# A change to a kernel

A Trainium2 kernel in Tile. Each change is traced through the code before it is run; then its result is given, and at the end why.

## The inputs

From the reference program:

~~~python
D_MODEL = 1024
BATCH = 1
SEQ = 1024
DEPTH = 2
CTX_LEN = 256
GRID_W = 64
ROPE_THETA = 10000.0
EPS = 1e-6
BLOCK = 128
HEAD_DIM = 64
D_MIX = D_MODEL
MLA_HEADS = 4
MLA_NOPE = 64
MLA_ROPE = 32
MLA_V = 64
MLA_Q_RANK = 256
MLA_KV_RANK = 128
GQA_HEADS = 4
GQA_KV_HEADS = 2
SWA_HEADS = 4
SWA_KV_HEADS = 2
WINDOW = 128
SSD_HEADS = 4
SSD_HEAD_DIM = 64
SSD_GROUPS = 2
SSD_STATE = 128
SSD_CONV = 5
SSD_CHUNK = 128
SSD_INNER = SSD_HEADS * SSD_HEAD_DIM
SSD_CONV_DIM = SSD_INNER + 2 * SSD_GROUPS * SSD_STATE
A_WIDTHS = (MLA_Q_RANK, MLA_KV_RANK, MLA_ROPE, MLA_HEADS * MLA_V)
B_WIDTHS = (GQA_HEADS * HEAD_DIM, GQA_KV_HEADS * HEAD_DIM, GQA_KV_HEADS * HEAD_DIM, GQA_HEADS * HEAD_DIM)
C_WIDTHS = (SWA_HEADS * HEAD_DIM, SWA_KV_HEADS * HEAD_DIM, SWA_KV_HEADS * HEAD_DIM, SWA_HEADS * HEAD_DIM)
D_WIDTHS = (SSD_INNER, SSD_CONV_DIM, 2 * SSD_HEADS)
IN_WIDTHS = A_WIDTHS + B_WIDTHS + C_WIDTHS + D_WIDTHS
IN_COLS = sum(IN_WIDTHS)
~~~

The reference program's inputs, by name, type and shape:

~~~text
x: float32 [1, 1024, 1024]
c: float32 [1, 1024]
ctx: float32 [1, 256, 1024]
c_ctx: float32 [1024]
norm_w: float32 [2, 1024]
w_mod: float32 [2, 1024, 3072]
b_mod: float32 [2, 3072]
w_in: float32 [2, 1024, 3240]
mla_q_norm: float32 [2, 256]
mla_kv_norm: float32 [2, 128]
mla_w_q_up: float32 [2, 256, 384]
mla_w_kv_up: float32 [2, 128, 512]
gqa_q_norm: float32 [2, 64]
gqa_k_norm: float32 [2, 64]
swa_sink: float32 [2, 4]
ssd_conv_w: float32 [2, 5, 768]
ssd_conv_b: float32 [2, 768]
ssd_a_log: float32 [2, 2, 4]
ssd_dt_bias: float32 [2, 2, 4]
ssd_d: float32 [2, 4]
ssd_norm_w: float32 [2, 256]
w_out: float32 [2, 1024, 1024]
final_norm_w: float32 [1024]
~~~

## The kernel

This version passes the check below. Parts that the changes do not touch are left out, as marked.

~~~python
from contextlib import ExitStack
import numpy as np
import concourse.bass as bass
import concourse.tile as tile
from concourse import mybir
from concourse._compat import with_exitstack
F32 = mybir.dt.float32
F32R = mybir.dt.float32r
AF = mybir.ActivationFunctionType
ALU = mybir.AluOpType
AX = mybir.AxisListType
PSUM = bass.MemoryType.PSUM
DRAM = bass.MemoryType.DRAM
P = 128
DM = 1024
NCTX = 256
NLAT = 1024
NT = NCTX + NLAT
NTILE = NT // P
NSLOT = 36
LEAD = 2
ADD_V = 2
EPS = 1e-6
GROUPS = [(0, 256), (256, 512), (768, 512)]
MLA_SCALE = 96.0 ** -0.5
HEAD_SCALE = 0.125
PC_BMOD, PC_NW, PC_QN, PC_KVN, PC_CW, PC_CB, PC_SN, PC_N = 0, 24, 32, 34, 35, 65, 71, 73
PR_DTB, PR_AL, PR_SINK, PR_SKIP, PR_GQ, PR_GK, PR_N = 0, 8, 16, 20, 24, 88, 152
FM_CQ, FM_CKV, FM_KRDT, FM_GATE, FM_Z, FM_X, FM_B, FM_C, FM_N = 0, 2, 3, 4, 10, 12, 14, 16, 18
@with_exitstack
def hybrid_block(ctx, tc, x, ctxt, c_t, w_fm, w_tm, w_mod, b_gate, p_col, p_row, w_qu, w_kvu, w_out,
                 fnw, consts, rope_tm, rope_fm, out, dbg=None):
    nc = tc.nc
    DEPTH = w_fm.shape[0]
    cp = ctx.enter_context(tc.tile_pool(name="cp", bufs=1))
    sp = ctx.enter_context(tc.tile_pool(name="sp", bufs=1))
    tp = ctx.enter_context(tc.tile_pool(name="tp", bufs=1))
    dp = ctx.enter_context(tc.tile_pool(name="dp", bufs=1, space=DRAM))
    pp = ctx.enter_context(tc.tile_pool(name="pp", bufs=1, space=PSUM))
    mm = nc.tensor.matmul
    free_slots = list(range(NSLOT))
    class Slot:
        def __init__(self, shape, dt, name):
            assert free_slots, f"no slot left for {name}"
            self.i = free_slots.pop(0)
            self.t = sp.tile(shape, dt, tag=f"s{self.i}", name=name)
        def free(self):
            free_slots.append(self.i)
    class Tok:
        def __init__(self, cx, lat):
            self.cx, self.lat = cx, lat
        def __call__(self, lo, n, p0=0, p1=P):
            if lo < NCTX:
                return self.cx[p0:p1, lo:lo + n]
            return self.lat[p0:p1, lo - NCTX:lo - NCTX + n]
        def tile(self, t, p0=0, p1=P):
            return self(t * P, P, p0, p1)
    def toks(names, dt, with_ctx=True):
        out_, slots = [], []
        pack = None
        for i, nm in enumerate(names):
            if with_ctx and i % 4 == 0:
                pack = Slot([P, 4, NCTX], dt, nm + "_cx")
                slots.append(pack)
            lat = Slot([P, NLAT], dt, nm)
            slots.append(lat)
            out_.append(Tok(pack.t[:, i % 4, :] if with_ctx else None, lat.t))
        return out_, slots
    def free_all(slots):
        for s in slots:
            s.free()
    def small(shape, name, tag, bufs=2, dt=F32):
        return tp.tile(shape, dt, tag=tag, bufs=bufs, name=name)
    def ring(tag, bufs, cols):
        def f(shape=(P, cols), dt=F32, name=tag):
            return tp.tile(list(shape), dt, tag=tag, bufs=bufs, name=name)
        return f
    tm, ac, bg = ring("tm", 6, 512), ring("ac", 6, 512), ring("bg", 5, 1024)
    PS_BUFS = {"MX": 3, "S2": 2, "ACC": 1, "TR": 2}
    def ps(tag, name=None):
        return pp.tile([P, 512], F32, tag=tag, bufs=PS_BUFS[tag], name=name or f"ps_{tag}")
    def mm3(o, lh, ll, rh, rl, first, last):
        mm(o, lhsT=lh, rhs=rh, start=first, stop=False)
        mm(o, lhsT=ll, rhs=rh, start=False, stop=False)
        mm(o, lhsT=lh, rhs=rl, start=False, stop=last)
    def f32(ap):
        return ap.bitcast(F32)
    cst = cp.tile([P, 6 * P], F32, name="cst")
    nc.sync.dma_start(out=cst, in_=consts[:, 0:6 * P])
    ident, tri_u, tri_l, st_u, st_l, ones = [cst[:, i * P:(i + 1) * P] for i in range(6)]
    ident_r = cp.tile([P, P], F32R, name="ident_r")
    nc.vector.tensor_copy(ident_r, ident)
    mask_f = tm(name="mask_f")
    nc.sync.dma_start(out=mask_f[:, 0:384], in_=consts[:, 6 * P:])
    mask_r = cp.tile([P, 384], F32R, name="mask_r")
    nc.vector.tensor_copy(mask_r, mask_f[:, 0:384])
    mhalf = cp.tile([P, 16], F32, name="mhalf")
    nc.vector.memset(mhalf, -0.5)
    cs = cp.tile([P, 8, 32], F32, name="cs")
    nc.vector.memset(cs, 0.0)
    c_raw = small([P, 8, 2], "c_raw", "c_raw", 1)
    nc.sync.dma_start(out=c_raw, in_=c_t)
    c_th = small([P, 8, 2], "c_th", "c_th", 1)
    nc.scalar.activation(out=c_th, in_=c_raw, func=AF.Tanh, scale=0.5)
    nc.vector.scalar_tensor_tensor(out=c_th, in0=c_th, scalar=1.0, in1=c_raw, op0=ALU.add, op1=ALU.mult)
    nc.vector.tensor_scalar(out=cs[:, :, 0:2], in0=c_th, scalar1=0.5, scalar2=None, op0=ALU.mult)
    rtm = cp.tile([P, 8, 96], F32, name="rtm")
    rfm = cp.tile([P, NLAT], F32, name="rfm")
    cos_fm = rfm[64:96]
    sin_fm = rfm[96:128]
    d_qkv = [dp.tile([NT, 512], F32, name=f"d_qkv{i}") for i in range(2)]
    d_gate = [dp.tile([P, NT], F32, name=f"d_gate{i}") for i in range(8)]
    d_xbc = [dp.tile([P, NT], F32, name=f"d_xbc{i}") for i in range(6)]
    d_xbt = [dp.tile([P, NT], F32, name=f"d_xbt{i}") for i in range(4)]
    d_gr = [dp.tile([2, DM], F32, name=f"d_gr{i}") for i in range(DEPTH)]
    d_rs = [dp.tile([8, P], F32, name=f"d_rs{i}") for i in range(4)]
    n_unit = [0]
    d_x = dp.tile([NT, DM], F32, name="d_x")
    pcol, prow, modt = {}, {}, {}
    def load_params(L):
        pcol[L] = small([P, PC_N], "pcol", "pcol")
        nc.sync.dma_start(out=pcol[L], in_=p_col[L])
        prow[L] = small([P, PR_N], "prow", "prow")
        nc.sync.dma_start(out=prow[L], in_=p_row[L])
    def load_tok(t, src, with_ctx=True):
        if with_ctx:
            nc.sync.dma_start(out=t.cx, in_=src[:, 0:NCTX])
        nc.sync.dma_start(out=t.lat, in_=src[:, NCTX:NT])
    def mod_steps(L):
        st = {}
        def unit(k, n):
            w = bg(name="wm")
            nc.sync.dma_start(out=w, in_=w_mod[L, k * P:(k + 1) * P, n * 1024:(n + 1) * 1024])
            return [w[:, 0:512], w[:, 512:1024]]
        def step_a(k):
            if k == 0:
                st["a"] = ps("TR", name="ps_moda")
            w = unit(k, 0) + unit(k, 1)
            for j in range(4):
                mm(st["a"][32 * j:32 * j + 32, :], lhsT=cs[:, k, :], rhs=w[j], start=(k == 0), stop=(k == 7))
            if k == 7:
                row = tm(name="mrow")
                nc.scalar.copy(row, st["a"])
                pt_ = ps("TR", name="ps_modt")
                for b in range(4):
                    nc.tensor.transpose(pt_[:, b * P:(b + 1) * P], row[:, b * P:(b + 1) * P], ident)
# ... lines 147 to 158 left out
        def step_g(k):
            if k == 0:
                st["g"] = ps("TR", name="ps_modg")
            w = unit(k, 2)
            for j in range(2):
# ... lines 164 to 172 left out
    def split_w(src, name, n=1024):
        raw = bg((P, n), name=name + "_raw")
        nc.sync.dma_start(out=raw, in_=src)
        hi = Slot([P, n], F32R, name + "_hi")
        lo = Slot([P, n], F32R, name + "_lo")
        nc.scalar.copy(hi.t, raw)
        nc.vector.tensor_tensor(out=lo.t, in0=raw, in1=f32(hi.t), op=ALU.subtract)
        return hi, lo
    def fm_rms(srcs, nfeat, eps, groups, consumer):
        for (lo, n) in groups:
            nt = n // P
            pss = ps("TR", name="ps_ssq")
            sqs = []
            for s in srcs:
                q = tm(name="sq")
                nc.scalar.activation(out=q[:, :n], in_=s(lo, n), func=AF.Square)
                sqs.append(q)
            for t in range(nt):
                for i, q in enumerate(sqs):
                    mm(pss[:, t:t + 1], lhsT=q[:, t * P:(t + 1) * P], rhs=ones[:, 0:1],
                       start=(i == 0), stop=(i == len(sqs) - 1))
            rs = small([P, 4], "rs", "rs", 3)
            nc.vector.tensor_scalar(out=rs[:, :nt], in0=pss[:, :nt], scalar1=1.0 / nfeat, scalar2=eps,
# ... lines 196 to 198 left out
            nc.vector.tensor_tensor(out=dg[:, :n].rearrange("p (t q) -> p t q", q=P),
                                    in0=ident.unsqueeze(1).to_broadcast([P, nt, P]),
                                    in1=rs[:, :nt].unsqueeze(2).to_broadcast([P, nt, P]), op=ALU.mult)
            psb = ps("TR", name="ps_rbc")
            mm(psb[:, :n], lhsT=ones, rhs=dg[:, :n], start=True, stop=True)
            for i in range(len(srcs)):
                consumer(i, lo, n, psb[:, :n])
    def unit_rms(xt):
        ssq = small([P, 1], "ssq", "ssq", 4)
        junk = bg(name="junk")
        nc.scalar.activation(out=junk, in_=xt, func=AF.Square, accum_out=ssq)
        rs = small([P, 1], "xrs", "xrs", 4)
        nc.vector.tensor_scalar(out=rs, in0=ssq, scalar1=1.0 / DM, scalar2=EPS, op0=ALU.mult, op1=ALU.add)
        nc.gpsimd.tensor_tensor(out=rs, in0=rs, in1=mhalf[:, 0:1], op=ALU.pow)
        return rs
    def x_hat(xt):
        rs = unit_rms(xt)
        nc.vector.tensor_scalar(out=xt, in0=xt, scalar1=rs, scalar2=None, op0=ALU.mult)
    def alloc_ht():
        hh, s1 = toks([f"hh{k}" for k in range(8)], F32R)
        hl, s2 = toks([f"hl{k}" for k in range(8)], F32R)
        return hh, hl, s1 + s2
    def make_ht(L, xs, ht):
        a_mod, sh = modt[L]
        hh, hl, _ = ht
        for gi, (lo, n) in enumerate(GROUPS):
            s = 1 if gi == 0 else 0
            for k in range(8):
                pst = ps(["S2", "ACC", "MX"][k % 3], name="ps_xt")
                for t in range(n // P):
                    nc.tensor.transpose(pst[:, t * P:(t + 1) * P], xs[lo // P + t].t[:, k * P:(k + 1) * P], ident)
# ... lines 230 to 236 left out
            for t in range(n // P):
                xs[lo // P + t].free()
    class Ssd:
        def __init__(self, L, need_ctx):
            self.L, self.need_ctx, self.pr = L, need_ctx, prow[L]
        def decays(self, dt_raw):
            pr = self.pr
            pdt = ps("TR", name="ps_dt")
            for t in range(NTILE):
                nc.tensor.transpose(pdt[:, t * 8:t * 8 + 8], dt_raw.tile(t, 0, 8), ident[0:8, 0:8])
# ... lines 247 to 267 left out
            nc.vector.tensor_tensor(out=dta, in0=dt, in1=am.unsqueeze(1).to_broadcast(S80), op=ALU.mult)
            pcum = ps("TR", name="ps_cum")
            for i, tri in enumerate((tri_u, tri_l, ones)):
                mm(pcum[:, i * 80:i * 80 + 80], lhsT=tri, rhs=dta.rearrange("p t c -> p (t c)"), start=True, stop=True)
            for d in range(2):
# ... lines 273 to 281 left out
        def alloc_y(self):
            (self.y, self.y_slots) = toks(["yd0", "yd1"], F32, self.need_ctx)
        def steps(self, g):
            S = {}
# ... lines 286 to 288 left out
            def begin():
                S["pack"] = Slot([P, 4, NCTX], F32, "ssd_cx")
                S["pack2"] = Slot([P, 4, NCTX], F32, "st_cx")
                for i, nm in enumerate(("xt", "bt")):
                    S[nm + "_s"] = Slot([P, NLAT], F32, nm)
                    S[nm] = Tok(S["pack"].t[:, i, :], S[nm + "_s"].t)
                    load_tok(S[nm], d_xbt[2 * i + g])
                for d in range(2):
                    S["sts", d] = Slot([P, NLAT], F32, "st")
                    S["st", d] = Tok(S["pack2"].t[:, d, :], S["sts", d].t)
                    nc.gpsimd.memset(S["st", d].tile(order[d][0]), 0.0)
                ma = ac(name="ma")
# ... lines 301 to 304 left out
            def state(i):
                for d in range(2):
# ... lines 307 to 309 left out
                    nc.gpsimd.tensor_tensor(out=xw.rearrange("p (h e) -> p h e", h=2),
                                            in0=S["xt"].tile(t).rearrange("p (h e) -> p h e", h=2),
                                            in1=dec[:, t, c0:c0 + 2].unsqueeze(2).to_broadcast([P, 2, 64]), op=ALU.mult)
                    pst = ps("S2", name="ps_state")
                    mm(pst[:, 0:P], lhsT=S["bt"].tile(t), rhs=xw, start=True, stop=True)
                    s, sn = S["st", d].tile(t), S["st", d].tile(nx)
# ... lines 316 to 319 left out
            def middle():
                S["bt_s"].free()
                for i, nm in enumerate(("bf", "cf")):
                    S[nm + "_s"] = Slot([P, NLAT], F32, nm)
                    S[nm] = Tok(S["pack"].t[:, 2 + i, :], S[nm + "_s"].t)
                    load_tok(S[nm], d_xbc[2 + 2 * i + g], need_ctx)
            def chunk(t):
                tt = []
                t2 = bg((P, 2, 256), name="T")
                for d, tri in ((0, tri_u), (1, tri_l)):
                    w = t2[:, d, :]
                    nc.gpsimd.tensor_tensor(
                        out=w.rearrange("p (h q) -> p h q", h=2), in0=tri.unsqueeze(1).to_broadcast([P, 2, P]),
                        in1=dt[:, t, g * 4 + d * 2:g * 4 + d * 2 + 2].unsqueeze(2).to_broadcast([P, 2, P]), op=ALU.mult)
                    tt.append(w)
                pseg = ps("S2", name="ps_seg")
                for h in range(2):
                    q = slice(h * P, (h + 1) * P)
# ... lines 338 to 344 left out
                nc.vector.tensor_tensor(out=wm, in0=wm, in1=e, op=ALU.mult)
                pcb = ps("S2", name="ps_cb")
                mm(pcb[:, 0:P], lhsT=S["bf"].tile(t), rhs=S["cf"].tile(t), start=True, stop=True)
                nc.vector.tensor_tensor(out=wm.rearrange("p (h q) -> p h q", h=2),
                                        in0=pcb[:, 0:P].unsqueeze(1).to_broadcast([P, 2, P]),
                                        in1=wm.rearrange("p (h q) -> p h q", h=2), op=ALU.mult)
                py = ps("ACC", name="ps_y")
                xt = S["xt"].tile(t)
                for h in range(2):
                    mm(py[:, 256 + h * 64:256 + h * 64 + 64], lhsT=wm[:, h * P:(h + 1) * P], rhs=xt[:, h * 64:h * 64 + 64],
                       start=True, stop=True)
                for d in range(2):
                    mm(py[:, d * P:(d + 1) * P], lhsT=S["cf"].tile(t), rhs=S["st", d].tile(t), start=True, stop=True)
# ... lines 358 to 367 left out
                nc.vector.tensor_tensor(out=yy, in0=yy, in1=py[:, 256:384], op=ALU.add)
                pyt = ps("TR", name="ps_yt")
                nc.tensor.transpose(pyt[:, 0:P], yy, ident)
                nc.scalar.copy(self.y[g].tile(t), pyt[:, 0:P])
            def end():
                free_all([S[k] for k in ("pack", "pack2", "xt_s", "bf_s", "cf_s", ("sts", 0), ("sts", 1))])
            return ([begin] + [lambda i=i: state(i) for i in range(NTILE - 1)] + [middle]
                    + [lambda t=t: chunk(t) for t in range(0 if need_ctx else 2, NTILE)] + [end])
        def finish(self):
# ... lines 377 to 379 left out
            for i in range(2):
                load_tok(zs[i], d_gate[6 + i], need_ctx)
                for (lo, n) in groups:
                    nc.gpsimd.tensor_tensor(out=self.y[i](lo, n), in0=self.y[i](lo, n), in1=zs[i](lo, n), op=ALU.mult)
            free_all(slots)
            def cons(i, lo, n, rb):
                nc.vector.scalar_tensor_tensor(out=self.y[i](lo, n), in0=self.y[i](lo, n),
                                               scalar=pcol[L][:, PC_SN + i:PC_SN + i + 1], in1=rb,
                                               op0=ALU.mult, op1=ALU.mult)
            fm_rms(self.y, 256, 4 * EPS, groups, cons)
    def in_proj(L, ht, need_ctx, side, follow):
        hh, hl, ht_slots = ht
        res = {}
        LATG = GROUPS if need_ctx else GROUPS[1:]
        ssd = Ssd(L, need_ctx)
        lat_tok, lat_slots = toks(["krdt"], F32)
        krdt = lat_tok[0]
        pack = lat_slots[0].t
        def tok_in_pack(i, nm):
            s = Slot([P, NLAT], F32, nm)
            lat_slots.append(s)
            return Tok(pack[:, i, :], s.t)
        def ev_copy(key):
            def f(lo, n, p):
                nc.scalar.copy(res[key](lo, n), p)
            return f
        def ev_krdt(lo, n, p):
            nc.scalar.copy(krdt(lo, n, 0, 8), p[0:8, :])
            if lo < NCTX:
                nc.scalar.copy(krdt(lo, n, 64, 96), p[64:96, :])
            else:
                r = slice(lo - NCTX, lo - NCTX + n)
                a, b = tm(name="ka"), tm(name="kb")
                nc.vector.tensor_tensor(out=a[64:96, :n], in0=p[64:96, :], in1=cos_fm[:, r], op=ALU.mult)
                nc.vector.tensor_tensor(out=b[64:96, :n], in0=p[96:128, :], in1=sin_fm[:, r], op=ALU.mult)
                nc.vector.tensor_tensor(out=krdt(lo, n, 64, 96), in0=a[64:96, :n], in1=b[64:96, :n], op=ALU.add)
        def ev_gate(i):
            def f(lo, n, p):
                th = tm(name="th")
                nc.scalar.activation(out=th[:, :n], in_=p, func=AF.Tanh, scale=0.5)
                nc.vector.scalar_tensor_tensor(out=th[:, :n], in0=th[:, :n], scalar=1.0, in1=p, op0=ALU.add, op1=ALU.mult)
                nc.sync.dma_start(out=d_gate[i][:, lo:lo + n], in_=th[:, :n])
            return f
        def conv_prep(i, has_ctx):
            xl = Slot([P, NLAT + 4], F32, "xpad")
            xc = tm((P, NCTX + 4), name="xpadc") if has_ctx else None
            for t, n in ((xl.t, NLAT), (xc, NCTX)):
                if t is not None:
                    nc.gpsimd.memset(t[:, 0:2], 0.0)
                    nc.gpsimd.memset(t[:, n + 2:n + 4], 0.0)
            def f(lo, n, p):
                o = xc[:, 2:2 + n] if lo < NCTX else xl.t[:, 2 + lo - NCTX:2 + lo - NCTX + n]
                nc.scalar.copy(o, p)
            return (xl, xc), f
        def conv_fin(i, xp, has_ctx):
            xl, xc = xp
            w = halfw[:, i * 5:(i + 1) * 5]
            vl = Slot([P, NLAT], F32, "cv")
            parts = [(xl.t, vl.t, NLAT)]
            if has_ctx:
                parts.insert(0, (xc, tm((P, NCTX), name="cvc"), NCTX))
            for src, v, n in parts:
                nc.vector.tensor_scalar(out=v, in0=src[:, 0:n], scalar1=w[:, 0:1], scalar2=halfb[:, i:i + 1],
                                        op0=ALU.mult, op1=ALU.add)
                for j in range(1, 5):
                    nc.vector.scalar_tensor_tensor(out=v, in0=src[:, j:j + n], scalar=w[:, j:j + 1], in1=v,
                                                   op0=ALU.mult, op1=ALU.add)
            xl.free()
            for (lo, n) in (GROUPS if has_ctx else GROUPS[1:]):
                v = parts[0][1] if lo < NCTX else vl.t[:, lo - NCTX:lo - NCTX + n]
                th = tm(name="cth")
                nc.scalar.activation(out=th[:, :n], in_=v, func=AF.Tanh)
# ... lines 452 to 455 left out
                    pst = ps("S2", name="ps_sxt")
# ... lines 457 to 504 left out
        def run(n):
            for _ in range(n):
                if todo:
                    todo.pop(0)()
        def after_decays():
            ssd.decays(krdt)
        def start_ssd():
            ssd.alloc_y()
            for g in range(2):
                todo.extend(ssd.steps(g))
        def norm(keys, nfeat, groups, col):
            srcs = [res[k] for k in keys]
            def cons(i, lo, n, rb):
                nc.vector.scalar_tensor_tensor(out=srcs[i](lo, n), in0=srcs[i](lo, n), scalar=pcol[L][:, col + i:col + i + 1],
                                               in1=rb, op0=ALU.mult, op1=ALU.mult)
            fm_rms(srcs, nfeat, EPS, groups, cons)
# ... lines 521 to 527 left out
        def before_cq(k):
            def f():
                if k == 0:
                    run(1000)
                    ssd.finish()
                    res["ssd"] = ssd
                res["cq", k] = tok_in_pack(1 + k, f"cq{k}")
            return f
        def before_ckv():
            res["ckv"] = tok_in_pack(3, "ckv")
        for i in range(2):
            jobs.append(("fm", FM_CQ + i, LATG, ev_copy(("cq", i)), before_cq(i),
                         (lambda: norm([("cq", 0), ("cq", 1)], 256, LATG, PC_QN)) if i else None))
        jobs.append(("fm", FM_CKV, GROUPS, ev_copy("ckv"), before_ckv, lambda: norm(["ckv"], 128, GROUPS, PC_KVN)))
        for br in range(2):
            for half in range(2):
                jobs.append(("tm", (br, half), range(NTILE) if (need_ctx or half) else range(2, NTILE), None, None, None))
        jobs.append(("last", FM_GATE + 5, LATG, ev_gate(5), None, None))
        def fetch(j):
            if j[0] == "tm":
                br, half = j[1]
                return [split_w(w_tm[L, br, half, :, u, :], f"wtm{u}") for u in range(2)]
            return [split_w(w_fm[L, j[1]], "wfm")]
        nxt = fetch(jobs[0])
        for ji, j in enumerate(jobs):
            w, nxt = nxt, None
            if j[4] is not None:
                j[4]()
            if ji + 1 < len(jobs):
                nxt = fetch(jobs[ji + 1])
            if j[0] == "last":
# ... lines 559 to 561 left out
                while side:
                    side.pop(0)()
                res["krdt"], res["slots"] = krdt, lat_slots
                pieces = follow(res)
                pss = [ps("MX", name="ps_fm")[:, :n] for lo, n in j[2]]
                for k in range(8):
                    for p, (lo, n) in zip(pss, j[2]):
                        mm3(p, whi[:, k, :], wlo[:, k, :], hh[k](lo, n), hl[k](lo, n), k == 0, k == 7)
                    i0 = k + 1 + k // 4
                    free_all([ht_slots[i0], ht_slots[10 + i0]])
                    if k % 4 == 3:
                        free_all([ht_slots[5 * (k // 4)], ht_slots[10 + 5 * (k // 4)]])
                    if k >= 4:
                        pieces.pop(0)()
                for p, (lo, n) in zip(pss, j[2]):
                    j[3](lo, n, p)
                for f in pieces:
                    f()
            elif j[0] in ("fm", "conv"):
                hi, lo_ = w[0]
                whi = hi.t.rearrange("p (k c) -> p k c", c=P)
# ... lines 583 to 585 left out
                else:
                    ev = j[3]
                for gi, (lo, n) in enumerate(j[2]):
                    run(2)
                    p = ps("MX", name="ps_fm")[:, :n]
                    for k in range(8):
                        mm3(p, whi[:, k, :], wlo[:, k, :], hh[k](lo, n), hl[k](lo, n), k == 0, k == 7)
                    ev(lo, n, p)
                if j[0] == "conv":
                    conv_fin(j[3], xp, j[2][0][0] == 0)
                if side and ji >= 15:
                    side.pop(0)()
            else:
                whi = [u[0].t.rearrange("p (k c) -> p k c", c=256) for u in w]
                wlo = [u[1].t.rearrange("p (k c) -> p k c", c=256) for u in w]
                for ti, t in enumerate(j[2]):
                    p = ps("MX", name="ps_tm")[:, :256]
                    for k in range(8):
                        mm3(p, hh[k].tile(t), hl[k].tile(t), whi[k // 4][:, k % 4, :], wlo[k // 4][:, k % 4, :], k == 0, k == 7)
                    tm_tile(j[1][0], j[1][1], t, p)
                    if side and ti % 3 == 2:
                        side.pop(0)()
            for u in w:
                free_all(u)
            if j[5] is not None:
                j[5]()
        return res
    def attention(L, res, need_ctx, y, late):
        pr = prow[L]
        state = {}
        groups = GROUPS if need_ctx else GROUPS[1:]
        def ones_row(tok, row):
            for lo, n in ((0, NCTX), (NCTX, NLAT)):
                nc.vector.tensor_copy(tok(lo, n, row, row + 1), ones[row:row + 1, 0:1].to_broadcast([1, n]))
        def aux(op, names):
            op["aux"], slots = toks(names, F32)
            op["free"] += slots
            return op["aux"]
        def split(dst_hi, dst_lo, src, eng):
            nc.scalar.copy(dst_hi, src)
            eng.tensor_tensor(out=dst_lo, in0=src, in1=f32(dst_hi), op=ALU.subtract)
        def prep_a(op, pair):
            def begin():
                op["v"], op["gate"] = aux(op, ["va", "gate"])
# ... lines 630 to 639 left out
                ks, s = toks(["kh0", "kl0", "kh1", "kl1"], F32R)
                op["free"] += s
                op["k"] = [(ks[0], ks[1]), (ks[2], ks[3])]
                for h in range(2):
                    ones_row(op["k"][h][0], 96)
            def keys(lo, n):
                wkh, wkl = op["wk"]
                nh, nl = tm(dt=F32R, name="kvh"), tm(dt=F32R, name="kvl")
                split(nh[:, :n], nl[:, :n], res["ckv"](lo, n), nc.gpsimd)
                p = ps("TR", name="ps_k")
                mm3(p[:, :n], wkh[:, 0:P], wkl[:, 0:P], nh[:, :n], nl[:, :n], True, True)
                for h in range(2):
# ... lines 652 to 654 left out
                    nc.vector.tensor_tensor(out=kl(lo, n, 0, 64), in0=src, in1=f32(kh(lo, n, 0, 64)), op=ALU.subtract)
                    split(kh(lo, n, 64, 96), kl(lo, n, 64, 96), res["krdt"](lo, n, 64, 96), nc.gpsimd)
                p = ps("TR", name="ps_v")
                for t in range(n // P):
                    c = slice(t * P, (t + 1) * P)
                    mm3(p[:, c], nh[:, c], nl[:, c], wkh[:, P:256], wkl[:, P:256], True, True)
                nc.scalar.copy(op["v"](lo, n), p[:, :n])
            def alloc_q():
                qs, s = toks(["qh0", "ql0", "qh1", "ql1"], F32R, need_ctx)
                op["free"] += s
                op["q"] = [(qs[0], qs[1]), (qs[2], qs[3])]
            def queries(lo, n):
                wqh, wql = op["wq"]
                cq = []
                for k in range(2):
                    c_h, c_l = tm(dt=F32R, name="cqh"), tm(dt=F32R, name="cql")
                    split(c_h[:, :n], c_l[:, :n], res["cq", k](lo, n), nc.gpsimd)
                    cq.append((c_h, c_l))
                for h in range(2):
                    p = ps("TR", name="ps_q")
                    for k in range(2):
                        c = slice(k * 256 + h * P, k * 256 + h * P + P)
                        mm3(p[:, :n], wqh[:, c], wql[:, c], cq[k][0][:, :n], cq[k][1][:, :n], k == 0, k == 1)
                    qh, ql = op["q"][h]
                    f = tm(name="qf")
                    if lo < NCTX:
                        nc.scalar.copy(f[0:96, :n], p[0:96, :n])
                    else:
                        r = slice(lo - NCTX, lo - NCTX + n)
                        nc.scalar.copy(f[0:64, :n], p[0:64, :n])
                        b = tm(name="qb")
# ... lines 686 to 689 left out
            def end():
                if pair == 1:
                    free_all(res["slots"])
            op.update(kd=96, scale=MLA_SCALE, br=0, pair=pair, free=[])
            return ([begin] + [lambda g=g: keys(*g) for g in GROUPS] + [alloc_q]
                    + [lambda g=g: queries(*g) for g in groups] + [end])
        def prep_g(op, br, pair):
            dq = d_qkv[br - 1].rearrange("(t p) c -> p t c", p=P)
            def load(tok, c0, n, with_ctx):
                v = lambda a: a.rearrange("p (t c) -> p t c", c=P)[:, :, 0:n]
                if with_ctx:
                    nc.sync.dma_start(out=v(tok.cx), in_=dq[:, 0:2, c0:c0 + n])
                nc.sync.dma_start(out=v(tok.lat), in_=dq[:, 2:, c0:c0 + n])
            def begin():
                names = ["gate", "qt"] + (["kt", "vt"] if pair == 0 else [])
                t_, slots = toks(names, F32)
                op["gate"], op["qt"] = t_[0], t_[1]
                if pair == 0:
                    state["kt"], state["vt"] = t_[2], t_[3]
                    load(t_[2], 256, P, True)
                    load(t_[3], 384, P, True)
                    state["late"] = [slots[0]] + slots[3:]
                    op["free"] += [slots[1]]
                else:
                    op["free"] += slots[0:2] + state["late"]
                op["qslot"] = slots[2]
                load(op["qt"], pair * P, P, need_ctx)
                load_tok(op["gate"], d_gate[br * 2 + pair], need_ctx)
                op["v"] = state["vt"]
                ks, s = toks(["kk", "k1"], F32R)
                op["free"] += s
                op["k"] = [tuple(ks)]
                ones_row(ks[1], 64)
            def keys(lo, n):
                kk, k1 = op["k"][0]
                p = ps("TR", name="ps_kt")
                for t in range(n // P):
                    nc.tensor.transpose(p[0:64, t * P:(t + 1) * P],
                                        state["kt"].tile(lo // P + t)[:, pair * 64:pair * 64 + 64], ident)
                nc.scalar.copy(kk(lo, n, 0, 64), p[0:64, :n])
                nc.scalar.copy(k1(lo, n, 0, 64), p[0:64, :n])
                nc.vector.tensor_tensor(out=kk(lo, n, 64, 128), in0=p[0:64, :n], in1=f32(kk(lo, n, 0, 64)), op=ALU.subtract)
            def alloc_q():
                qs, s = toks(["qq0", "ql0", "qq1", "ql1"], F32R, need_ctx)
                op["free"] += s
                op["q"] = [(qs[0], qs[1]), (qs[2], qs[3])]
            def queries(lo, n):
                p = ps("TR", name="ps_qt")
                for t in range(n // P):
                    nc.tensor.transpose(p[:, t * P:(t + 1) * P], op["qt"].tile(lo // P + t), ident)
                for h in range(2):
                    qq, ql = op["q"][h]
                    src = p[h * 64:h * 64 + 64, :n]
                    nc.scalar.copy(qq(lo, n, 0, 64), src)
                    nc.scalar.copy(qq(lo, n, 64, 128), src)
                    nc.vector.tensor_tensor(out=ql(lo, n, 0, 64), in0=src, in1=f32(qq(lo, n, 0, 64)), op=ALU.subtract)
            op.update(kd=64, scale=HEAD_SCALE, br=br, pair=pair, free=[])
            return ([begin] + [lambda g=g: keys(*g) for g in GROUPS] + [alloc_q]
                    + [lambda g=g: queries(*g) for g in groups] + [lambda: op["qslot"].free()])
        def maxima(op, gi):
            lo, n = GROUPS[gi]
            nt = n // P
            br, kd = op["br"], op["kd"]
            npc = 1 if gi == 0 else (3 if br < 2 else 2)
            st = {}
            def scored(h, parts, dst):
                qh = op["q"][h][0]
                kh = op["k"][h][0] if br == 0 else op["k"][0][0]
                p = ps("MX", name="ps_s")
                w = parts[0][2]
                for u, (t, k0, w, mo) in enumerate(parts):
                    o = p[:, u * w:(u + 1) * w]
                    mm(o, lhsT=qh(lo + t * P, P, 0, kd), rhs=kh(k0, w, 0, kd), start=True, stop=mo is None)
                    if mo is not None:
                        mm(o, lhsT=ident_r, rhs=mask_r[:, mo:mo + w], start=False, stop=True)
                nu = len(parts)
                nc.vector.tensor_reduce(out=dst, in_=p[:, :nu * w].rearrange("p (u k) -> p u k", u=nu), axis=AX.X, op=ALU.max)
            def begin():
                st["mp"] = small([P, 2, 4, 3], "mp", "mp", 2)
            def ctx_part(h, t2):
                scored(h, [(t2 + u, 0, NCTX, None) for u in range(2)], st["mp"][:, h, t2:t2 + 2, 0])
            def lat_part(h, t, c):
                if br < 2:
                    scored(h, [(t, NCTX + c * 512, 512, None)], st["mp"][:, h, t, 1 + c:2 + c])
                else:
                    i = lo // P + t
                    j0, j1 = max(2, i - 1), min(NTILE - 1, i + 1)
                    scored(h, [(t, j0 * P, (j1 - j0 + 1) * P, (j0 - i + 1) * P)], st["mp"][:, h, t, 1:2])
            def end():
                mt = small([P, 8], "mt", "mt", 2)
                mv = mt[:, 0:2 * nt].rearrange("p (h t) -> p h t", h=2)
                nc.vector.tensor_reduce(out=mv, in_=st["mp"][:, :, 0:nt, 0:npc], axis=AX.X, op=ALU.max)
                if br == 2:
                    p0 = op["pair"] * 2
                    nc.vector.tensor_tensor(out=mv, in0=mv, in1=sink8[:, p0:p0 + 2].unsqueeze(2).to_broadcast([P, 2, nt]), op=ALU.max)
                pm = ps("TR", name="ps_m")
                nc.tensor.transpose(pm[0:2 * nt, 0:P], mt[:, :2 * nt], ident)
                ng = tm((8, P), F32R, name="ng")
                nc.scalar.activation(out=ng[0:2 * nt, :], in_=pm[0:2 * nt, 0:P], func=AF.Copy, scale=-1.0)
                for h in range(2):
                    nc.sync.dma_start(out=f32(op["q"][h][1](lo, n, kd, kd + 1)), in_=f32(ng[h * nt:(h + 1) * nt, :]))
                if br == 2:
                    es = ac(name="es")
                    for h in range(2):
                        r = slice(32 * h, 32 * h + 1)
                        hd = op["pair"] * 2 + h
                        nc.sync.dma_start(out=es[r, :n], in_=f32(ng[h * nt:(h + 1) * nt, :]))
                        nc.scalar.activation(out=es[r, :n], in_=es[r, :n], func=AF.Exp, scale=HEAD_SCALE,
                                             bias=pr[r, PR_SINK + hd:PR_SINK + hd + 1])
                    op["es", gi] = es
            r = [begin]
            for h in range(2):
                r += [lambda h=h, t=t: ctx_part(h, t) for t in range(0, nt, 2)]
                if gi > 0:
                    r += [lambda h=h, t=t, c=c: lat_part(h, t, c) for t in range(nt) for c in range(2 if br < 2 else 1)]
            return r + [end]
        def key_blocks(br, gi):
            lo, n = GROUPS[gi]
            if gi == 0:
                return [(kb, 0, n, None) for kb in range(2)]
            if br < 2:
                return [(kb, 0, n, None) for kb in range(NTILE)]
            r = [(kb, 0, n, None) for kb in range(2)]
            i0, i1 = lo // P, (lo + n) // P - 1
            for j in range(max(2, i0 - 1), min(NTILE - 1, i1 + 1) + 1):
                a, b = max(i0, j - 1), min(i1, j + 1)
                r.append((j, (a - i0) * P, (b - a + 1) * P, (a - j + 1) * P))
            return r
        def main(op, gi, pieces):
            lo, n = GROUPS[gi]
            nt = n // P
            br, kd = op["br"], op["kd"]
            acc = ps("ACC", name="ps_acc")
            sums = [None, None]
            blocks = key_blocks(br, gi)
            def scores(bi):
                kb, c0, w, mo = blocks[bi]
                k = lambda tok, rows: tok.tile(kb, 0, rows)
                pts = bg((P, 2, 512), name="P")
                pts = [pts[:, 0, :], pts[:, 1, :]]
                for h in range(2):
                    st = ps("S2", name="ps_st")[:, :w]
                    q0, q1 = op["q"][h]
                    q = lambda tok, rows: tok(lo + c0, w, 0, rows)
# ... lines 834 to 838 left out
                    else:
                        k0, k1 = op["k"][0]
                        mm(st, lhsT=k(k0, 128), rhs=q(q0, 128), start=True, stop=False)
                        if mo is not None:
                            mm(st, lhsT=ident_r, rhs=mask_r[:, mo:mo + w], start=False, stop=False)
                        mm(st, lhsT=k(k1, 65), rhs=q(q1, 65), start=False, stop=True)
                    nc.scalar.activation(out=pts[h][:, :w], in_=st, func=AF.Exp, scale=op["scale"])
                return pts
            def values(bi, pts):
                kb, c0, w, mo = blocks[bi]
                for h in range(2):
                    v0 = h * 64 if br == 0 else op["pair"] * 64
                    mm(acc[h * 64:h * 64 + 64, c0:c0 + w], lhsT=op["v"].tile(kb)[:, v0:v0 + 64], rhs=pts[h][:, :w],
                       start=(bi == 0), stop=(bi == len(blocks) - 1))
                for h in range(2):
                    if bi == 0:
                        sums[h] = pts[h]
                    elif bi == 1:
                        s = ac(name="ac")
                        nc.gpsimd.tensor_tensor(out=s[:, :n], in0=sums[h][:, :n], in1=pts[h][:, :n], op=ALU.add)
# ... lines 859 to 861 left out
                        eng = nc.vector if bi % 3 == ADD_V else nc.gpsimd
                        eng.tensor_tensor(out=s[:, c0:c0 + w], in0=s[:, c0:c0 + w], in1=pts[h][:, :w], op=ALU.add)
            prev = None
            total, done = len(pieces), 0
            for bi in range(len(blocks)):
                cur = scores(bi)
                if prev is not None:
                    values(bi - 1, prev)
                prev = cur
                want = min(total, -(-total * (bi + 1) // max(1, len(blocks) - LEAD)))
                while done < want:
                    pieces[done]()
                    done += 1
            values(len(blocks) - 1, prev)
            if br == 2:
                for h in range(2):
                    r = slice(32 * h, 32 * h + 1)
                    nc.vector.tensor_tensor(out=sums[h][r, :n], in0=sums[h][r, :n], in1=op["es", gi][r, :n], op=ALU.add)
            o = tm(name="o")
            nc.scalar.copy(o[:, :n], acc[:, :n])
            ss = small([P, 8], "asum", "asum", 2)
            for h in range(2):
                pss = ps("TR", name="ps_sum")
                for t in range(nt):
                    nc.tensor.transpose(pss[:, t * P:(t + 1) * P], sums[h][:, t * P:(t + 1) * P], ident)
                for t in range(nt):
                    junk = tm((P, P), name="junk")
                    nc.scalar.activation(out=junk, in_=pss[:, t * P:(t + 1) * P], func=AF.Copy, scale=2.0,
                                         accum_out=ss[:, h * nt + t:h * nt + t + 1])
            nc.vector.reciprocal(out=ss[:, :2 * nt], in_=ss[:, :2 * nt])
            pr_ = ps("TR", name="ps_rt")
            nc.tensor.transpose(pr_[0:2 * nt, 0:P], ss[:, :2 * nt], ident)
            row = tm((8, P), name="rrow")
            nc.scalar.copy(row[0:2 * nt, :], pr_[0:2 * nt, 0:P])
            dr = d_rs[n_unit[0] % 4]
            n_unit[0] += 1
            nc.sync.dma_start(out=dr[0:2 * nt, :], in_=row[0:2 * nt, :])
            rb = tm(name="rb")
            for h in range(2):
                nc.sync.dma_start(out=rb[h * 64:h * 64 + 64, :n],
                                  in_=dr[h * nt:(h + 1) * nt, :].rearrange("t q -> (t q)").unsqueeze(0).to_broadcast([64, n]))
            nc.gpsimd.tensor_tensor(out=o[:, :n], in0=o[:, :n], in1=op["gate"](lo, n), op=ALU.mult)
            nc.vector.tensor_tensor(out=y[br * 2 + op["pair"]](lo, n), in0=rb[:, :n], in1=o[:, :n], op=ALU.mult)
        sink8 = small([P, 4], "sink8", "sink8", 2)
        nc.vector.tensor_scalar(out=sink8, in0=pr[:, PR_SINK:PR_SINK + 4], scalar1=8.0, scalar2=None, op0=ALU.mult)
        units = [(br, pair, gi) for br in range(3) for pair in range(2) for gi in range(0 if need_ctx else 1, 3)]
        ops = {}
        def prep(u):
            br, pair, gi = u
            r = []
            if (br, pair) not in ops:
                op = ops[br, pair] = {}
                r = prep_a(op, pair) if br == 0 else prep_g(op, br, pair)
            return r + maxima(ops[br, pair], gi)
        yield prep(units[0])
        y_slots = []
        for i, u in enumerate(units):
            pieces = prep(units[i + 1]) if i + 1 < len(units) else []
            br, pair, gi = u
            if br * 2 + pair not in y:
                if need_ctx and br * 2 + pair == 0:
                    pk = Slot([P, 4, NCTX], F32, "y_cx")
                    y_slots.append(pk)
                if need_ctx and br == 2:
                    pk = res["ssd"].y_slots[0]
                s = Slot([P, NLAT], F32, f"y{br}{pair}")
                y_slots.append(s)
                y[br * 2 + pair] = Tok(pk.t[:, br * 2 + pair - (2 if br == 2 else 0), :] if need_ctx else None, s.t)
            if (br, pair) == (2, 1):
                pieces = pieces + [late] * 4
            main(ops[br, pair], gi, pieces)
            if gi == 2:
                free_all(ops[br, pair]["free"])
        yield y_slots
    def out_proj(L, y, need_ctx, wo):
        last = L == DEPTH - 1
        while len(wo) < 8:
            wo.append(split_w(w_out[L, len(wo)], "wo"))
        gb = {}
        for s in ([1, 0] if need_ctx else [0]):
            gb[s] = [ac(name="gb") for _ in range(2)]
            for j in range(2):
                nc.sync.dma_start(out=gb[s][j], in_=d_gr[L][s:s + 1, j * 512:(j + 1) * 512].to_broadcast([P, 512]))
        if last:
            fw = Slot([P, DM], F32, "fw")
            nc.sync.dma_start(out=fw.t, in_=fnw.to_broadcast([P, DM]))
        xs = {}
        def prep(t):
            c = slice(t * P, (t + 1) * P)
            yh, yl = bg((P, 8, P), F32R, name="yh"), bg((P, 8, P), F32R, name="yl")
            for k in range(8):
                nc.scalar.copy(yh[:, k, :], y[k].tile(t))
                nc.vector.tensor_tensor(out=yl[:, k, :], in0=y[k].tile(t), in1=f32(yh[:, k, :]), op=ALU.subtract)
            xt = Slot([P, DM], F32, "xres")
            if L == 0:
                src = ctxt[c, :] if t < 2 else x[t * P - NCTX:(t + 1) * P - NCTX, :]
            else:
                src = d_x[c, :]
            nc.sync.dma_start(out=xt.t, in_=src)
            return yh, yl, xt
        ts = list(range(0 if need_ctx else 2, NTILE))
        nxt = prep(ts[0])
        for t in ts:
            c = slice(t * P, (t + 1) * P)
            yh, yl, xt = nxt
            g = gb[1 if t < 2 else 0]
            if t + 1 < NTILE:
                nxt = prep(t + 1)
            for j in range(2):
                p = ps("S2", name="ps_o")
                js = slice(j * 512, (j + 1) * 512)
                for k in range(8):
                    mm3(p, yh[:, k, :], yl[:, k, :], wo[k][0].t[:, js], wo[k][1].t[:, js], k == 0, k == 7)
                d = tm(name="dl")
                nc.vector.tensor_tensor(out=d, in0=p, in1=g[j], op=ALU.mult)
                nc.gpsimd.tensor_tensor(out=xt.t[:, js], in0=xt.t[:, js], in1=d, op=ALU.add)
            if not last:
                if t >= 2:
                    nc.sync.dma_start(out=d_x[c, :], in_=xt.t)
                x_hat(xt.t)
                xs[t] = xt
            else:
                rs = unit_rms(xt.t)
                nc.vector.scalar_tensor_tensor(out=xt.t, in0=xt.t, scalar=rs, in1=fw.t, op0=ALU.mult, op1=ALU.mult)
                nc.sync.dma_start(out=out[t * P - NCTX:(t + 1) * P - NCTX, :], in_=xt.t)
                xt.free()
        for w in wo:
            free_all(w)
        if last:
            fw.free()
        return xs
    load_params(0)
    xs = {}
    def first_x(ts):
        for t in ts:
            xs[t] = Slot([P, DM], F32, "x0")
            nc.sync.dma_start(out=xs[t].t, in_=ctxt[t * P:(t + 1) * P, :] if t < 2 else x[t * P - NCTX:(t + 1) * P - NCTX, :])
            x_hat(xs[t].t)
    mod_a, mod_g = mod_steps(0)
# ... lines 1001 to 1006 left out
    for L in range(DEPTH):
        need_ctx = L < DEPTH - 1
# ... lines 1009 to 1017 left out
        y, wo, gen = {}, [], []
        def late():
            if len(wo) < 8 and len(free_slots) >= 2:
                wo.append(split_w(w_out[L, len(wo)], "wo"))
        def follow(res):
            for i in range(2):
                y[6 + i] = res["ssd"].y[i]
            gen.append(attention(L, res, need_ctx, y, late))
            return next(gen[0])
        res = in_proj(L, ht, need_ctx, side, follow)
        y_slots = next(gen[0])
        xs = out_proj(L, y, need_ctx, wo)
        free_all(y_slots + res["ssd"].y_slots)
_INS = ["x", "ctxt", "c_t", "w_fm", "w_tm", "w_mod", "b_gate", "p_col", "p_row", "w_qu", "w_kvu", "w_out",
        "fnw", "consts", "rope_tm", "rope_fm"]
_OUTS = [((NLAT, DM), "float32")]
def _rope_tables(rot_dim):
    f = np.float32
    rows = NLAT // 64
    row = np.repeat(np.arange(rows, dtype=f), 64)
    col = np.tile(np.arange(64, dtype=f), rows)
    nf = rot_dim // 4
    inv = f(10000.0) ** (-np.arange(nf, dtype=f) / f(nf))
    ang = np.concatenate([row[:, None] * inv, col[:, None] * inv], axis=-1).astype(f)
    return np.cos(ang), np.sin(ang)
def layout(x, c, ctx, c_ctx, norm_w, w_mod, b_mod, w_in, mla_q_norm, mla_kv_norm, mla_w_q_up, mla_w_kv_up,
           gqa_q_norm, gqa_k_norm, swa_sink, ssd_conv_w, ssd_conv_b, ssd_a_log, ssd_dt_bias, ssd_d, ssd_norm_w,
           w_out, final_norm_w):
    A = lambda a: np.asarray(a)
    f = np.float32
    L = norm_w.shape[0]
# ... lines 1049 to 1088 left out
def kernel(**inputs):
# ... lines 1090 to 1095 left out
    for name in _INS:
        a = data[name]
        arrays[f"in_{name}_dram"] = a
        args.append(nc.dram_tensor(f"in_{name}_dram", a.shape, mybir.dt.from_np(a.dtype), kind="ExternalInput").ap())
    for i, (shape, dtype) in enumerate(_OUTS):
        dt = mybir.dt.from_np(np.dtype(dtype))
        args.append(nc.dram_tensor(f"out_{i}_dram", shape, dt, kind="ExternalOutput").ap())
# ... lines 1103 to 1107 left out
~~~

## The check

Each version is built for the chip and then run in the instruction-level simulator with its race detector on. The run must end, and the outputs must be finite and agree with the reference within bounds. A version can fail by a data race, a semaphore race, a deadlock, NaN or inf, wrong values, a read of memory that it has not written, or a refusal by the build. The simulator fills memory that was never written with NaN and refuses most reads of bytes that still belong to an earlier tile. Tile gives a tile its slot at its first write; tiles of one tag take their slots in the order in which the code first writes them, while other ready work may be reordered; a deadlock over slots is found when the kernel is built.

## Change 1, to the kernel above

~~~diff
--- before.py
+++ after.py
@@ -76,7 +76,7 @@
             return tp.tile(list(shape), dt, tag=tag, bufs=bufs, name=name)
         return f
     tm, ac, bg = ring("tm", 6, 512), ring("ac", 6, 512), ring("bg", 5, 1024)
-    PS_BUFS = {"MX": 3, "S2": 2, "ACC": 1, "TR": 2}
+    PS_BUFS = {"MX": 4, "S2": 2, "ACC": 1, "TR": 1}
     def ps(tag, name=None):
         return pp.tile([P, 512], F32, tag=tag, bufs=PS_BUFS[tag], name=name or f"ps_{tag}")
     def mm3(o, lh, ll, rh, rl, first, last):
~~~

### Trace

1. The diff has one hunk, the `PS_BUFS` line. Tag "MX" goes from 3 to 4 slots and tag "TR" from 2 to 1. "S2" stays at 2 and "ACC" at 1. No shape, index, semaphore or operand changes. Each tile is `[P, 512]` F32.

2. Space: 512 × 4 B = 2 KiB per partition, one bank each. Before, 3+2+1+2 = 8 banks; after, 4+2+1+1 = 8. The Trainium skill's PSUM page gives 8 banks per partition, so the sum fits exactly and space gives no refusal.

3. MX with 4: `pss = [ps("MX", name="ps_fm")[:, :n] for lo, n in j[2]]` holds at most 3 tiles (GROUPS has 3). A fourth slot only loosens waits. `ps(["S2", "ACC", "MX"][k % 3])` is likewise unharmed. Closed.

4. TR with 1: does any TR tile stay open while a later TR tile is first written? Short uses first. In `main`, `ps_sum` for h=0 gets its transposes, then the `junk` activations read it; h=1 follows, then `ps_rt`, which is copied to `row`. In `maxima.end`, `ps_m` is read by the `ng` activation. In GQA `keys` and `queries`, each call takes one TR tile and reads it before returning. In `fm_rms`, `ps_ssq` is read into `rs` before `ps_rbc` is written, and the consumer reads `ps_rbc` before the next group. All of these need only one slot at a time.

5. The long use: `step_a` does `if k == 0: st["a"] = ps("TR", name="ps_moda")`, accumulates with `start=(k == 0), stop=(k == 7)`, and reads it only at k=7 by `nc.scalar.copy(row, st["a"])`. `step_g` opens `st["g"] = ps("TR", ...)` in the same way; its readout is left out. Either tile therefore owns the only TR bank across eight separate calls.

6. `pt_` at k=7 is written after the copy of `st["a"]` into `row`, so that pair alone works with one slot.

7. Where are the eight calls made? `in_proj` pops `side` one step at a time: `if side and ji >= 15: side.pop(0)()`, then in tm jobs at `ti % 3 == 2`, and finally `while side`. The building of `side` is in left-out lines (1009-1017); the step names and these popping sites are all that is printed. The job list's start is also left out. FM_N = 18 includes gate 5, which is the "last" job, leaving 17 fm/conv jobs if each feature block has one. CQ 0, CQ 1 and CKV are appended last, thus at ji = 14, 15, 16.

8. Trip ji = 15 (CQ 1): evacuations finish, then `side.pop(0)()` makes a k=0 step and takes the TR bank. Next, `j[5]()` runs `norm([("cq", 0), ("cq", 1)], ...)`, which enters `fm_rms` and writes `ps_ssq`, tag TR. With two slots it took the second one. Now it must wait until the modulation tile is released, which needs steps k=1 to 7 and the readout.
Trip ji = 16 makes step k=1 and then the CKV norm, again TR. A tm job of 10 tiles pops at ti = 2, 5, 8, so k=7 comes in the second tm job, well after both norms.

9. Can the scheduler run k=1 to 7 and the readout ahead of the norm? The k=7 readout of `step_a` goes to `row = tm(name="mrow")`, and tag "tm" has 6 slots first written in code order. In layer 0, LATG has three groups, so the CQ norm writes 3 × 2 = 6 `sq` tiles. Each is released only after its matmul into `ps_ssq`, which is the blocked write. The norm's `dg`, also a "tm" tile, is written from `rs`, which is read from `ps_ssq`, so `mrow`, later still in tag order, cannot get a slot. Cycle: `ps_ssq` waits for the `ps_moda` release, that waits for the copy into `mrow`, `mrow` waits in tag order behind the norm's `dg`, and `dg` waits for `ps_ssq`.

10. If `step_g` comes first in `side`, its readout destination is unseen, so this closing edge is not shown for it. Even if its bank were freed, a following `step_a(0)` would open a TR tile among the tm jobs, before `maxima` and `keys` need it. By then `while side` has drained before `follow(res)`. The escape would need the scheduler to hoist all of steps 1 to 7, with their ordered `bg` loads behind the `split_w` raws, above the blocked norm.

11. Races and stale reads: slot handover is still ordered by the tile releases, so a smaller count adds waits and no unordered access. Values are unaffected if it completes.

12. Ranking: the one serious fault is the modulation accumulator holding the single TR bank across `fm_rms`, met first at the CQ norm of layer 0 as a slot cycle when the kernel is built. The remaining doubt is the left-out composition of `side`. A deadlock is forecast.

Verdict before the run: it deadlocks (chance of passing: 4 in 100).

### Result

The version deadlocked.

~~~text
DeadlockException: Deadlock detected!
Tile kh1_5128 (needed by I-5133, InstTensorCopy from kernel.py::619) is waiting for a slot of tag 's11' of pool 'sp' (bufs=1); all of that tag's slots are held by hh0_289.
Tile kh0_cx_5811 (needed by I-5830, InstTensorCopy from kernel.py::625) is waiting for a slot of tag 's17' of pool 'sp' (bufs=1); all of that tag's slots are held by hh5_295.
Tile kh0_5812 (needed by I-5817, InstTensorCopy from kernel.py::619) is waiting for a slot of tag 's27' of pool 'sp' (bufs=1); all of that tag's slots are held by hl5_305.
Tile kh1_5814 (needed by I-5819, InstTensorCopy from kernel.py::619) is waiting for a slot of tag 's28' of pool 'sp' (bufs=1); all of that tag's slots are held by hl6_306.
Tile va_cx_5795 (needed by I-5798, InstDMACopy from kernel.py::127) is waiting for a slot of tag 's20' of pool 'sp' (bufs=1); all of that tag's slots are held by hl0_cx_298.
Tile gate_5797 (needed by I-5799, InstDMACopy from kernel.py::128) is waiting for a slot of tag 's26' of pool 'sp' (bufs=1); all of that tag's slots are held by hl4_304.
Tile gate_cx_6620 (needed by I-6631, InstDMACopy from kernel.py::127) is waiting for a slot of tag 's31' of pool 'sp' (bufs=1); all of that tag's slots are held by krdt_513.
Tile gate_6621 (needed by I-6632, InstDMACopy from kernel.py::128) is waiting for a slot of tag 's2' of pool 'sp' (bufs=1); all of that tag's slots are held by cq0_3055.
Tile ps_ssq_3230 (needed by I-3235, InstMatmult from kernel.py::192) is waiting for a slot of tag 'TR' of pool 'pp' (bufs=1); all of that tag's slots are held by ps_modg_3225.
Tile wtm0_hi_3866 (needed by I-3868, InstTensorCopy from kernel.py::178) is waiting for a slot of tag 's7' of pool 'sp' (bufs=1); all of that tag's slots are held by wtm0_hi_3295.
Tile wtm1_hi_3872 (needed by I-3874, InstTensorCopy from kernel.py::178) is waiting for a slot of tag 's6' of pool 'sp' (bufs=1); all of that tag's slots are held by wtm1_hi_3301.
[cut]
~~~

## Trying a fix

Steps 5, 8 and 10 found this fault: `ps_ssq_3230`, needed by `I-3235`, waits for the sole TR slot, held by `ps_modg_3225`. The message is cut. Moving `ps_modg`, and likewise `ps_moda`, to MX uses its added slot and keeps both new counts.

~~~diff
--- before.py
+++ after.py
@@ -135,5 +135,5 @@
         def step_a(k):
             if k == 0:
-                st["a"] = ps("TR", name="ps_moda")
+                st["a"] = ps("MX", name="ps_moda")
             w = unit(k, 0) + unit(k, 1)
             for j in range(4):
@@ -159,5 +159,5 @@
         def step_g(k):
             if k == 0:
-                st["g"] = ps("TR", name="ps_modg")
+                st["g"] = ps("MX", name="ps_modg")
             w = unit(k, 2)
             for j in range(2):
~~~

The long accumulators leave TR, whose printed uses each need one slot. An open accumulator takes one of four MX slots, while an ordinary projection job needs only one more. The three-tile `last` job runs after `while side` drains. The total stays eight banks. The remaining risk is a left-out line that keeps two TR tiles alive, or unseen modulation calls that leave more MX tiles open; neither seems likely. Chance of passing: 88 in 100.

The patched version passed the check.

The pass confirms that the build completes once both modulation accumulators leave TR, with "MX" at 4 and "TR" at 1; the patched version was not run on a chip. The patch cures the fault. While an accumulator is open, it gives up the MX slot that the change added. The run does not test the `ps_moda` line alone. Raising `ji >= 15` past the norms would be another place to mend, untested; it would rest on left-out lines, since the body of `tm_tile` is not printed.

## Why change 1 failed

The rule: a tile gets its slot at its first write and keeps it until its last use, and tiles of one tag are first written in code order. A tile kept open across several calls therefore needs a slot beside the one that the short uses share when such a use is written before its last read and the scheduler cannot bring that read forward. `"TR": 2` supplied both before the change. The edge that closes the cycle is not printed; it is likely the six-slot "tm" ring.

On a chip. The build stops while the instructions are being ordered, so no program exists and nothing reaches a chip.

The trace in hindsight. Steps 5 and 8 decided it: a modulation accumulator owns the only TR bank when an rms norm asks for its own, and the patched version passes with both accumulators on MX.

Step 9 is false in naming the holder: "`ps_ssq` waits for the `ps_moda` release". The message prints `ps_modg`, so the edge through `mrow` is not shown to be the one met. Step 10 allowed for `step_g` first and said that its closing edge was unseen; it stays unseen.

The counts hold: 3 × 2 = 6 `sq` tiles, and with a start at ji = 15, pops at ti = 2, 5, 8 put k=7 in the second tm job. The job indices 14 to 16 and the order of `side` rested on left-out lines. The result settles that `step_g` was open at a norm. Step 12 named the shared mechanism correctly.

To carry over. When the slots of a tag are cut, list every tile of that tag that stays open across separately traced calls, and check that the remaining slots hold it together with the uses of the tag that are written between its first write and its last read.
